# A change to a kernel

A Trainium2 kernel in raw Bass. Each change is traced through the code before it is run; then its result is given, and at the end why.

## The inputs

From the reference program:

~~~python
D_MODEL = 1024
BATCH = 1
SEQ = 256
DEPTH = 2
CHUNK = 64
N_A_LAYERS = DEPTH // 2
N_B_LAYERS = DEPTH - N_A_LAYERS
HEAD_DIM = 64
MIX_WIDTH = D_MODEL
MEM_HEADS = 4
MEM_WIDTH = MEM_HEADS * HEAD_DIM
MIXER_WIDTH = MIX_WIDTH - MEM_WIDTH
POOL_WINDOWS = (2, 4, 8, 16)
POOL_GROUPS = len(POOL_WINDOWS)
POOL_GROUP_WIDTH = MIXER_WIDTH // POOL_GROUPS
ATTN_HEADS = MIXER_WIDTH // HEAD_DIM
KV_HEADS = 4
GQA_GROUP = ATTN_HEADS // KV_HEADS
WINDOW = 128
WINDOW_CHUNKS = WINDOW // CHUNK
ROT_DIM = HEAD_DIM // 4
ROPE_THETA = 500000.0
D_FF = ((8 * D_MODEL // 3 + 127) // 128) * 128
N_MEM = 256
EPS = 1e-6
NEG_INF = -1e30
kernel_name = 'hybrid_pool_swa_sink_yoco_encoder'
_drawn_inputs = setup_inputs
def setup_inputs(seed: int = 0) -> dict:
    key = jax.random.key(seed)
    ks = jax.random.split(key, 26)
    def nrm(k, shape, fan_in):
        return jax.random.normal(k, shape, jnp.float32) * (fan_in ** -0.5)
    def gain(k, shape):
        return 1.0 + 0.05 * jax.random.normal(k, shape, jnp.float32)
    start = jax.random.randint(ks[2], (BATCH, 1), 0, 4096, dtype=jnp.int32) * CHUNK
    positions = (start + jnp.arange(SEQ, dtype=jnp.int32)[None, :]).astype(jnp.int32)
    return {
        'x': jax.random.normal(ks[0], (BATCH, SEQ, D_MODEL), jnp.float32),
        'mem': jax.random.normal(ks[1], (BATCH, N_MEM, D_MODEL), jnp.float32),
        'positions': positions,
        'ffn1_norm': gain(ks[3], (DEPTH, D_MODEL)),
        'ffn1_w_gate_up': nrm(ks[4], (DEPTH, D_MODEL, 2 * D_FF), D_MODEL),
        'ffn1_w_down': nrm(ks[5], (DEPTH, D_FF, D_MODEL), D_FF),
        'mix_norm': gain(ks[6], (DEPTH, D_MODEL)),
        'w_in': nrm(ks[7], (DEPTH, D_MODEL, MIX_WIDTH), D_MODEL),
        'w_out': nrm(ks[8], (DEPTH, MIX_WIDTH, D_MODEL), MIX_WIDTH),
        'pool_w': nrm(ks[9], (N_A_LAYERS, POOL_GROUPS, POOL_GROUP_WIDTH, POOL_GROUP_WIDTH), POOL_GROUP_WIDTH),
        'pool_scale': gain(ks[10], (N_A_LAYERS, MIXER_WIDTH)),
        'attn_q_norm': gain(ks[11], (N_B_LAYERS, HEAD_DIM)),
        'attn_sinks': 0.5 * jax.random.normal(ks[12], (N_B_LAYERS, ATTN_HEADS), jnp.float32),
        'kv_norm': gain(ks[13], (D_MODEL,)),
        'w_kv': nrm(ks[14], (D_MODEL, 2 * KV_HEADS * HEAD_DIM), D_MODEL),
        'k_norm': gain(ks[15], (HEAD_DIM,)),
        'mem_norm': gain(ks[16], (DEPTH, D_MODEL)),
        'w_mem_kv': nrm(ks[17], (DEPTH, D_MODEL, 2 * MEM_WIDTH), D_MODEL),
        'mem_q_norm': gain(ks[18], (DEPTH, HEAD_DIM)),
        'mem_k_norm': gain(ks[19], (DEPTH, HEAD_DIM)),
        'ffn2_norm': gain(ks[20], (DEPTH, D_MODEL)),
        'ffn2_w_gate_up': nrm(ks[21], (DEPTH, D_MODEL, 2 * D_FF), D_MODEL),
        'ffn2_w_down': nrm(ks[22], (DEPTH, D_FF, D_MODEL), D_FF),
    }
def setup_inputs(seed=0):
    import zlib
    import numpy as np
    out = dict(_drawn_inputs(seed))
    spreads = {}
    factors = {'attn_q_norm': 8.0,
     'attn_sinks': 8.0,
     'kv_norm': 7.912,
     'k_norm': 8.0,
     'mem_norm': 8.0,
     'mem_q_norm': 8.0,
     'mem_k_norm': 8.0}
    for name, (base, spread) in spreads.items():
        noise = np.random.default_rng([zlib.crc32(name.encode()), seed]).standard_normal(out[name].shape)
        drawn = base * np.exp(spread * noise) if base else spread * noise
        out[name] = __import__('jax').numpy.asarray(drawn.astype(out[name].dtype))
    for name, factor in factors.items():
        out[name] = (out[name] * factor).astype(out[name].dtype)
    return out
~~~

## The kernel

This version passes the check below. Parts that the changes do not touch are left out, as marked.

~~~python
from contextlib import ExitStack
import numpy as np
import concourse.bass as bass
from concourse import mybir
F32 = mybir.dt.float32
F32R = mybir.dt.float32r
I32 = mybir.dt.int32
ALU = mybir.AluOpType
ACT = mybir.ActivationFunctionType
AX = mybir.AxisListType
P = 128
D = 1024
S = 256
NT = S // P
KC = D // P
FF = ((8 * D // 3 + 127) // 128) * 128
FB = 256
STEPS = FF // FB
HD = 64
MIXER = 768
# ... lines 21 to 28 left out
CHUNK = 64
ROT = HD // 4
RH = ROT // 2
EPS = 1e-6
# ... lines 33 to 39 stand in the diff
TR_BANK = 6
KV_BANK = GU_BANK + 2
def two_pi_parts():
    a = np.floor(2 * np.pi * 2 ** 9) / 2 ** 9
# ... lines 44 to 81 left out
GAINS = 9
FIRST_GAINS = 2
WEIGHT_GAIN = {"mkv0": 2, "mkv1": 3}
# ... lines 85 to 91 stand in the diff
HEADNORMS = ["mk0", "mq0", "k1", "mk1", "qa1", "qm1"]
HEADSUMS = ["mk0", "mq0", "k1", ("qa1", 0), ("qa1", 1), "mk1", ("qm1", 0), ("qm1", 1)]
HEADREADY = ["k1", "mk1"]
HEADTS = [("mq0", 7, 1), ("mk1", 1, 3)]
# ... lines 96 to 98 left out
          ("band", 0, 0, 8, P), ("band", 1, 0, 8, P), ("band", 0, 8, 4, P), ("mem", 0, 0, MEMH, 2 * P),
          ("band", 1, 8, 4, P), ("mem", 1, 0, MEMH, 2 * P)]
LAYER_ROUNDS = [(0, 2), (2, 8)]
# ... lines 102 to 109 stand in the diff
EARLY = max(WINDOWS)
POOL_CHUNKS = MIXER // P
POOL_BANKS = ((4, 4), (5, 3), (1, 1), (0, 2))
# ... lines 113 to 116 left out
POOL_OUT_BANK = (SUM_BANK + 2, SUM_BANK, SUM_BANK + 3, GU_BANK + 1, SUM_BANK + 1, GU_BANK + 3)
SOFT = 1024
def shape_constants():
    ident = np.eye(P, dtype=np.float32)
# ... lines 121 to 132 left out
    return {
        "c_ident": ident,
# ... lines 135 to 139 left out
def encoder_kernel(nc, a, out):
    with ExitStack() as ctx:
        def sb(name, shape, dt=F32):
            return ctx.enter_context(nc.sbuf_tensor(name, shape, dt))
        def sem(name):
            return ctx.enter_context(nc.semaphore(name))
        ps = ctx.enter_context(nc.psum_tensor("ps", [P, 8, 512], F32))
# ... lines 147 to 157 left out
        both = sb("mainT", [P, KC, 2, S], F32R)
        tr_hi = {n: sb(f"{n}T_hi", [P, KC, S], F32R) for n in ("side", "y")}
        tr_lo = {n: sb(f"{n}T_lo", [P, KC, S], F32R) for n in ("side", "y")}
# ... lines 161 to 185 left out
        gain_rows = [pT[0:FIRST_GAINS * KC, 0, 0:P], pT[0:(GAINS - FIRST_GAINS) * KC, 0, P:2 * P]]
# ... lines 187 to 191 left out
        ident = sb("ident", [P, P])
# ... lines 193 to 214 left out
        warm = probs[:, 0, 0:256].bitcast(mybir.dt.bfloat16)
        gain_col = sb("gain_col", [P, FIRST_GAINS * KC + 2 * BLOCK])
        table_scratch = gain_col[:, FIRST_GAINS * KC + 2 * BLOCK - 1:]
        x_landed = [sem(f"x_landed{t}") for t in range(NT)]
# ... lines 219 to 229 left out
        first_landed = [sem(f"first_landed{k}") for k in range(KC)]
        first_x_landed = [sem(f"first_x_landed{t}") for t in range(NT)]
        second_x_landed = sem("second_x_landed")
# ... lines 233 to 238 stand in the diff
        hi_ready = [sem(f"hi_ready{s}") for s in range(SLOTS)]
        lo_ready = [sem(f"lo_ready{s}") for s in range(SLOTS)]
        weights_used = [sem(f"weights_used{s}") for s in range(SLOTS)]
        row_summed = sem("row_summed")
        row_scaled = sem("row_scaled")
        turned = [[sem(f"turned{t}{b}") for b in range(2)] for t in range(NT)]
        scaled = [[sem(f"scaled{t}{b}") for b in range(2)] for t in range(NT)]
        split_hi = [[sem(f"split_hi{t}{b}") for b in range(2)] for t in range(NT)]
        split_lo = [[sem(f"split_lo{t}{b}") for b in range(2)] for t in range(NT)]
# ... lines 248 to 260 left out
        h_ready = [[sem(f"h_ready{t}{b}") for b in range(2)] for t in range(NT)]
# ... lines 262 to 266 left out
        warm_ready = sem("warm_ready")
# ... lines 268 to 310 left out
        def sum_of(eng, r, t, b):
# ... lines 312 to 317 left out
            elif t == 0:
# ... lines 319 to 321 left out
        def half(w, b):
            return w[:, 2 * b:2 * b + 2, :]
        def split_no(name):
# ... lines 325 to 335 stand in the diff
            g = SPLIT_GAIN["H0"] * KC + k
            return gain_col[:, g:g + 1]
        def scaled_view(t, b):
            return z[:, t, b * 512:(b + 1) * 512].rearrange("p (k t) -> p k t", k=4)
        def row_scale(name, t):
            c = SUMS.index(name) * NT + t
            return row_rs[:, c:c + 1]
        def row_scaled_no(name, t):
            return SUMS.index(name) * NT + t + 1
# ... lines 345 to 349 left out
        def query_no(n, t):
            return QUERIES.index((n, t)) + 1
        def head_no(name):
            return HEADSUMS.index(name) + 1
        def turn_bank(name, t, b):
            return TURN_BANK.get((name, t, b), SUM_BANK + 2 * t + b)
        def turned_view(name, t, b):
            if name == "M":
                return mem_turned[b][:, :, t * P:(t + 1) * P]
            return ps[:, turn_bank(name, t, b), :].rearrange("p (k t) -> p k t", k=4)
# ... lines 360 to 362 left out
        def score_view(r):
            kind, t, h0, nh, width = ROUNDS[r]
            bank = ROUND_BANK[r]
            return ps[:, bank:bank + 2, 0:nh // 2 * width].rearrange("p w (q k) -> p w q k", k=width)
        def scale_view(r):
            kind, t, h0, nh, width = ROUNDS[r]
            if r < LAYER_ROUNDS[0][1]:
                return head_rs[:, HEADNORMS.index("mq0"), t * MEMH:(t + 1) * MEMH]
            if h0 == 0 and kind == "band":
                return head_rs[:, HEADNORMS.index("qa1"), 8 * t:8 * t + 8]
            first = 8 * t + (4 if kind == "mem" else 0)
            return head_rs[:, HEADNORMS.index("qm1"), first:first + 4]
# ... lines 375 to 396 left out
        def z_bank(l, t, n):
            return (SUM_BANK + t + 2 * (1 - n)) if l == 0 else (GU_BANK if n == 0 else SUM_BANK + 2) + t
# ... lines 399 to 401 left out
        def _(sp):
# ... lines 403 to 444 left out
            def load_x(t, b):
                sp.dma_start(h[:, t, b * 512:(b + 1) * 512],
                             x_dram[:, t, b * 512:(b + 1) * 512]).then_inc(x_landed[t], 16)
# ... lines 448 to 456 left out
            for k in range(4, KC):
# ... lines 458 to 484 left out
            for t, b in ((0, 0), (0, 1), (1, 0)):
                sp.wait_ge(h_ready[t][b], 6)
                sp.dma_start(out_dram[:, t, b * 512:(b + 1) * 512],
                             h[:, t, b * 512:(b + 1) * 512]).then_inc(out_landed, 16)
            for e in range(2):
                sp.wait_ge(h_ready[1][1], 6 + e)
                cols = slice(512 + e * 256, 512 + (e + 1) * 256)
                sp.dma_start(out_dram[:, 1, cols], h[:, 1, cols]).then_inc(out_landed, 16)
            sp.wait_ge(out_landed, 16 * (2 * NT + 1))
        @block.gpsimd
        def _(pool):
# ... lines 496 to 500 left out
            def row_roots(name):
                for t in range(NT):
                    c = SUMS.index(name) * NT + t
# ... lines 504 to 507 left out
            def head_roots(entry):
                name, t = (entry, None) if isinstance(entry, str) else entry
                x = HEADNORMS.index(name)
                cols = slice(0, 8) if t is None else slice(8 * t, 8 * t + 8)
                pool.wait_ge(head_summed, head_no(entry))
                share, eps = (1.0, EPS * HD) if "q" in name else (1.0 / HD, EPS)
# ... lines 514 to 520 stand in the diff
            nc.gpsimd.memset(head_gain_col[0:ROT, 4:5], 1.0).then_inc(ones_ready, 1)
            pool.wait_ge(ones_ready, 3)
            nc.gpsimd.memset(head_gain_col[HD:HD + ROT, 2:3], 1.0).then_inc(ones_ready, 1)
            nc.gpsimd.memset(head_gain_col[HD:HD + ROT, 4:5], 1.0).then_inc(ones_ready, 1)
# ... lines 525 to 556 left out
            for name, first, n in GAIN_ROWS[1:]:
                src = a[name].rearrange("l (k p) -> (l k) p", p=P) if n == 2 else a[name].rearrange("(k p) -> k p", p=P)
                row = (first - FIRST_GAINS) * KC
                pool.dma_start(gain_rows[1][row:row + n * KC, :], src).then_inc(gains_landed[1], 16)
            row_roots("H0")
            assert len(small) == SMALL_LOADS
            mem_tokens = a["mem"][0].rearrange("(i f) c -> f i c", f=BLOCK)
            for e in range((SMALL_LOADS + 3) // 4):
# ... lines 565 to 567 left out
                if e < KC // 2:
                    for k in (2 * e, 2 * e + 1):
                        for q in range(BLOCKS):
                            cols = slice(k * P + q * BLOCK, k * P + (q + 1) * BLOCK)
                            pool.dma_start(mem_blocks[q * BLOCK:(q + 1) * BLOCK, k, :].rearrange("f (i c) -> f i c", c=BLOCK),
                                           mem_tokens[:, :, cols]).then_inc(mem_blocks_landed, 16)
            row_roots("M")
            row_roots("H2")
# ... lines 576 to 587 left out
            row_roots("H3")
            row_roots("H45")
            head_roots("k1")
            pool.wait_ge(head_ready, HEADREADY.index("k1") + 1)
# ... lines 592 to 599 left out
            row_roots("H7")
# ... lines 601 to 605 left out
            row_roots("H8")
        @block.scalar
        def _(act):
            def high(stage, unit, j, halves=(0, 1), turn=0):
                s, c = unit
                landings = 32 if s == UNIT["ffn0", 1][0] else 0
                for b in halves:
# ... lines 613 to 617 left out
                    else:
                        for kk in (2 * b, 2 * b + 1):
                            g = WEIGHT_GAIN[stage] * KC + 4 * j + kk
                            ins = nc.scalar.activation(w_hi[s][:, kk, :], w_raw[s][:, kk, :], ACT.Copy,
                                                       scale=gain_col[:, g:g + 1])
                    ins.then_inc(hi_ready[s], 1)
            def high_first(k):
                s, _ = FIRST_UNIT[k // 4]
                act.wait_ge(first_landed[k], 16)
                nc.scalar.copy(w_hi[s][:, k % 4, :], w_raw[s][:, k % 4, :]).then_inc(hi_ready[s] if k % 2 else first_hi, 1)
# ... lines 628 to 637 left out
            def row_sum(name, t):
                src = ycat if name == "M" else h
                c = SUMS.index(name) * NT + t
                if name == "M":
                    act.wait_ge(mem_landed, 16)
                elif name == "H0":
                    act.wait_ge(first_x_landed[t], 16)
                    act.wait_ge(second_x_landed, 16)
                    act.wait_ge(x_landed[t], 16)
                else:
                    act.wait_ge(h_ready[t][0], STEP_OF[name])
                    act.wait_ge(h_ready[t][1], STEP_OF[name])
                if c > 0:
                    act.wait_ge(row_summed, c)
                nc.scalar.activation(squares, src[:, t, :], ACT.Square,
# ... lines 653 to 659 stand in the diff
                    src = turned_view(name, t, b)
                elif name == "Y1":
                    act.wait_ge(o_done, 2 * (LAYER_ROUNDS[1][0] + (t if b == 0 else 3 + 2 * t) + 1))
                    src = turned_view(name, t, b)
                else:
                    act.wait_ge(turned[t][b], turn_no(name))
                    src = turned_view(name, t, b)
                nc.scalar.copy(tr_hi[SPLIT_INTO.get(name, "main")][:, 4 * b:4 * b + 4, t * P:(t + 1) * P],
                               src).then_inc(split_hi[t][b], 1)
            def parts(f, c, fb):
                if fb == 0:
                    act.wait_ge(gu_done, f * STEPS + c + 1)
                elif isinstance(c, int) and (f, c) == (0, 0):
# ... lines 673 to 678 left out
                nc.scalar.copy(gate_up_f[:, :, fb, :],
                               ps[:, GU_BANK + 2 * fb:GU_BANK + 2 * fb + 2, S:2 * S]).then_inc(parts_copied, 1)
# ... lines 681 to 690 left out
            def gained(k, t):
                return nc.scalar.activation(tr_hi["main"][:, k, t * P:(t + 1) * P], first_turned_view(k, t), ACT.Copy,
                                            scale=first_gain(k))
            def split_first(k, t):
                act.wait_ge(first_turned[t], 1)
                gained(k, t).then_inc(first_x_hi, 1)
            def split_second(t):
# ... lines 698 to 703 stand in the diff
                e0 = f * STEPS
                def first_step():
                    if f == 0:
# ... lines 707 to 759 left out
                if FOLLOWING[name] is not None:
                    high_unit(FOLLOWING[name], 1)
                    into = "K45" if after == "H45" else after
# ... lines 763 to 768 left out
            def head_copy(y):
                name, bank, g = HEADTS[y]
# ... lines 771 to 774 left out
                src, dst = ps[:, bank, :], mqT if name == "mq0" else mkT
                nc.scalar.activation(dst[:, :, :].rearrange("p n t -> p (n t)"), src, ACT.Copy,
                                     scale=head_gain_col[:, g:g + 1]).then_inc(headT_ready, 1)
            def memory_key_copy():
                for landed in memory_keys_landed:
                    act.wait_ge(landed, 16 * BLOCKS * BLOCKS // 2)
                nc.scalar.activation(mkT[:, :, :].rearrange("p n (t c) -> p t n c", t=NT),
                                     memory_rows.rearrange("p (t n) c -> p t n c", t=NT), ACT.Copy,
                                     scale=head_gain_col[:, 0:1]).then_inc(headT_ready, 1)
            def key_copy():
                act.wait_ge(keys_landed, 16 * KVH * BLOCKS * BLOCKS)
                nc.scalar.activation(kT[:, :, :], key_rows, ACT.Copy, scale=head_gain_col[:, 2:3]).then_inc(headT_ready, 1)
            def query_copy(n, t):
                i = QUERIES.index((n, t))
# ... lines 789 to 791 left out
                if n == 0:
                    ins = nc.scalar.activation(dst, src, ACT.Copy, scale=head_gain_col[:, 4:5])
                else:
                    nc.scalar.activation(dst[:, 0:2, :], src[:, 0:2, :], ACT.Copy, scale=head_gain_col[:, 4:5])
                    ins = nc.scalar.activation(dst[:, 2:4, :], src[:, 2:4, :], ACT.Copy, scale=head_gain_col[:, 5:6])
                ins.then_inc(qT_ready, 1)
            def z_copy(l, n, t):
                norm = "H2" if l == 0 else "H7"
                done = Z_ORDER.index((l, n)) + 1
# ... lines 801 to 803 left out
                scale, src, cols = row_scale(norm, t), ps[:, z_bank(l, t, n), :], slice(n * 512, (n + 1) * 512)
                if l == 0 and n == 0:
                    ins = nc.scalar.activation(zp_hi[:, t, cols], src, ACT.Copy, scale=scale)
                elif l == 0:
                    nc.scalar.activation(z[:, t, MIXER:D], src[:, MIXER - 512:512], ACT.Copy, scale=scale)
                    ins = nc.scalar.activation(zp_hi[:, t, 512:MIXER], src[:, 0:MIXER - 512], ACT.Copy, scale=scale)
                else:
                    ins = nc.scalar.activation(z[:, t, cols], src, ACT.Copy, scale=scale)
                ins.then_inc(z_ready, 1)
            def query_squares(n, t):
                i = QUERIES.index((n, t))
# ... lines 815 to 819 left out
            def memory_high(t):
                act.wait_ge(o_done, 2 * (t + 1))
                nc.scalar.copy(tr_hi["y"][:, POOL_CHUNKS:KC, t * P:(t + 1) * P], memory_out(t)).then_inc(y_hi_ready, 1)
            def pool_high(i):
                k = POOL_OUT[i]
                act.wait_ge(pool_y_done, POOL_OUT_DONE[i])
                nc.scalar.activation(tr_hi["y"][:, k, :], pool_out(k), ACT.Copy,
                                     scale=pool_scale[:, k:k + 1]).then_inc(y_hi_ready, 1)
            def table_of(function):
                nc.scalar.activation(table_scratch[:, :], table_scratch[:, :], function)
            def exponentials(r):
# ... lines 831 to 836 left out
                for n, w, q, head in slots(r):
                    ins = nc.scalar.activation(probs_view(r)[:, n, :], score_view(r)[:, w, q, :], ACT.Exp,
                                               bias=neg_max[:, r % 2, n:n + 1], scale=scale_view(r)[:, head:head + 1],
# ... lines 840 to 842 left out
            act.dma_start(ident[:, :], a["c_ident"]).then_inc(ident_landed, 16)
# ... lines 844 to 847 left out
            nc.scalar.copy(gain_col[:, 0:FIRST_GAINS * KC], ps[:, TR_BANK, 0:FIRST_GAINS * KC]).then_inc(gains_ready, 1)
            act.wait_ge(gains_ready, 1)
            for k in range(2):
                split_first(k, 0)
                split_first(k, 1)
                high_first(k)
# ... lines 854 to 864 stand in the diff
            def sines():
                act.wait_ge(angle_ready, 1)
                nc.scalar.activation(rope[:, 6, :, :], rope[:, 4, :, :], ACT.Sin)
# ... lines 868 to 877 left out
            def attention_split_out(name, after):
                high_unit(name, 0, (0,))
                split("Y1", 1, 1)
# ... lines 881 to 890 left out
            ffn(0, "H0", "H2")
# ... lines 892 to 905 left out
            for i, (left, right) in enumerate(POOL_BANKS):
# ... lines 907 to 909 left out
                if left == right:
                    for c, rows in enumerate((slice(0, HD), slice(HD, P))):
                        nc.scalar.copy(pooledT[left][rows, :],
                                       ps[rows, SUM_BANK + i, c * S:(c + 1) * S]).then_inc(pooled_ready, 1)
                else:
                    place = POOL_PLACES.index(left)
                    nc.scalar.copy(pooled_first[:, place:place + 2, :],
                                   ps[:, SUM_BANK + i, :].rearrange("p (k t) -> p k t", k=2)).then_inc(pooled_ready, 1)
# ... lines 918 to 925 left out
            pool_split_out("ffn1", "H3")
            ffn(1, "H3", "H45", sines)
            high_unit("ffn2", 0)
            split("H45", 0, 0)
            split("H45", 1, 0)
            high_unit("ffn2", 1)
            split("H45", 0, 1)
            for t in range(NT):
                product_done(act, t, kv_done, 1, UNIT["kv", 1])
                act.wait_ge(row_scaled, row_scaled_no("H45", t))
                nc.scalar.activation(kv_sb[:, t, :], ps[:, KV_BANK + t, :], ACT.Copy,
                                     scale=row_scale("H45", t)).then_inc(kv_ready, 1)
            split("H45", 1, 1)
            ffn(2, "H45", "H7")
# ... lines 940 to 961 left out
            split("Y1", 0, 0)
            query_squares(1, 1)
            split("Y1", 1, 0)
# ... lines 965 to 971 left out
            split("Y1", 0, 1)
# ... lines 973 to 977 left out
            attention_split_out("ffn3", "H8")
            ffn(3, "H8", None)
        @block.vector
        def _(dve):
# ... lines 982 to 986 left out
            def low(stage, unit, j, halves=(0, 1), turn=0):
                s, c = unit
                for b in halves:
# ... lines 990 to 993 left out
                    else:
                        for kk in (2 * b, 2 * b + 1):
                            g = WEIGHT_GAIN[stage] * KC + 4 * j + kk
# ... lines 997 to 1010 left out
            def scale(name, t, b):
                g = SPLIT_GAIN[name] * KC + 4 * b
                dve.wait_ge(turned[t][b], turn_no(name))
                if name == "H45":
                    dve.wait_ge(split_lo[t][b], split_no("K45"))
                    dve.wait_ge(split_hi[t][b], split_no("K45"))
                nc.vector.tensor_tensor(scaled_view(t, b), turned_view(name, t, b),
                                        gain_col[:, g:g + 4].unsqueeze(2).to_broadcast([P, 4, P]),
                                        ALU.mult).then_inc(scaled[t][b], 1)
            def split(name, t, b):
                dest = SPLIT_INTO.get(name, "main")
                hi = tr_hi[dest][:, 4 * b:4 * b + 4, t * P:(t + 1) * P]
                lo = tr_lo[dest][:, 4 * b:4 * b + 4, t * P:(t + 1) * P]
                dve.wait_ge(split_hi[t][b], split_no(name))
                nc.vector.tensor_tensor(lo, scaled_view(t, b) if name in SCALES else turned_view(name, t, b),
                                        hi.bitcast(F32), ALU.subtract).then_inc(split_lo[t][b], 1)
            def gained(k, t):
                return nc.vector.scalar_tensor_tensor(
                    out=tr_lo["main"][:, k, t * P:(t + 1) * P], in0=first_turned_view(k, t), scalar=first_gain(k),
                    in1=tr_hi["main"][:, k, t * P:(t + 1) * P].bitcast(F32), op0=ALU.mult, op1=ALU.subtract)
            def split_first(k, t):
                dve.wait_ge(first_x_hi, first_quarter_no(k, t))
                gained(k, t).then_inc(first_x_lo, 1)
            def split_second(t):
# ... lines 1035 to 1040 stand in the diff
            def mem_turns():
                dve.wait_ge(mem_blocks_landed, 16 * KC * BLOCKS)
                for b in range(2):
                    nc.vector.transpose(mem_turned[b].rearrange("p k t -> p (k t)"),
# ... lines 1045 to 1048 left out
            def scale_rows(norm):
                first = SUMS.index(norm) * NT
# ... lines 1051 to 1060 left out
            def gain_columns():
                dve.wait_ge(gains_landed[1], 16 * (len(GAIN_ROWS) - 1))
                for r in range(2):
                    for i in range(BLOCKS):
                        c = FIRST_GAINS * KC + r * BLOCK
# ... lines 1066 to 1068 left out
            def adds(f, c, fb):
                bank = GU_BANK + 2 * fb
                n = (f * STEPS + c) * 2 + (fb + 1)
                dve.wait_ge(parts_copied, n)
                nc.vector.tensor_tensor(silu_g[:, fb, :], ps[:, bank, 0:S], silu_g[:, fb, :],
                                        ALU.add).then_inc(gate_summed, 1)
                nc.vector.tensor_tensor(act_f[:, fb, :], ps[:, bank + 1, 0:S], act_f[:, fb, :],
# ... lines 1076 to 1095 left out
            def residual(r, norm, t, b):
# ... lines 1097 to 1102 left out
                nc.vector.scalar_tensor_tensor(out=part, in0=ps[:, SUM_BANK + 2 * t + b, :], scalar=weight, in1=part,
                                               op0=ALU.mult, op1=ALU.add).then_inc(h_ready[t][b], 1)
            def ffn(f, norm, after, behind=None):
                name = f"ffn{f}"
                gate = UNIT[name, "gate"]
                r = SUM_STAGES.index(name)
# ... lines 1109 to 1168 left out
                if after is None:
# ... lines 1170 to 1176 left out
                    for e in range(2):
                        dve.wait_ge(last_done, e + 1)
                        part = h[:, 1, 512 + e * 256:512 + (e + 1) * 256]
                        nc.vector.scalar_tensor_tensor(out=part, in0=ps[:, GU_BANK + e, 0:256],
                                                       scalar=row_scale(norm, 1), in1=part,
                                                       op0=ALU.mult, op1=ALU.add).then_inc(h_ready[1][1], 1)
# ... lines 1183 to 1203 left out
            def head_sums(name):
# ... lines 1205 to 1209 left out
                nc.vector.tensor_reduce(head_ss[:, HEADNORMS.index(name), 0:n], sq, AX.X, ALU.add).then_inc(head_summed, 1)
# ... lines 1211 to 1315 left out
            def pool_split_out(name, after):
                r = SUM_STAGES.index("out0")
# ... lines 1318 to 1320 left out
                scale(after, 0, 0)
# ... lines 1322 to 1324 left out
                scale(after, 1, 0)
                residual(r, None, 0, 1)
                split(after, 1, 0)
                scale(after, 0, 1)
# ... lines 1329 to 1332 left out
            def attention_split_out(name, after):
                r = SUM_STAGES.index("out1")
                residual(r, None, 0, 0)
                low_unit(name, 0, (0,))
                split("Y1", 1, 1)
                low_unit(name, 0, (1,))
                residual(r, None, 0, 1)
                scale(after, 0, 0)
# ... lines 1341 to 1343 left out
                scale(after, 0, 1)
                residual(r, None, 1, 1)
                low_unit(name, 1, (0,))
# ... lines 1347 to 1352 stand in the diff
                split_first(k, 1)
                low_first(k)
# ... lines 1355 to 1367 stand in the diff
            def pooled_share():
                i = POOL_BANKS.index((SWAPPED, SWAPPED))
                dve.wait_ge(pooled_done, i + 1)
                nc.vector.tensor_copy(pooledT[SWAPPED][HD:P, :], ps[0:HD, SUM_BANK + i, 0:S])
                link(nc.vector.tensor_copy(pooledT[SWAPPED][0:HD, :], ps[HD:P, SUM_BANK + i, S:2 * S]))
# ... lines 1373 to 1378 left out
            def memory_low(t):
                cols = slice(t * P, (t + 1) * P)
                dve.wait_ge(y_hi_ready, t + 1)
                nc.vector.tensor_tensor(tr_lo["y"][:, POOL_CHUNKS:KC, cols], memory_out(t),
                                        tr_hi["y"][:, POOL_CHUNKS:KC, cols].bitcast(F32),
# ... lines 1384 to 1390 left out
            def pool_low(n, t):
                cols = slice(0, 512) if n == 0 else slice(512, MIXER)
                dve.wait_ge(row_scaled, row_scaled_no("H2", t))
                dve.wait_ge(z_ready, Z_ORDER.index((0, n)) * NT + t + 1)
                nc.vector.scalar_tensor_tensor(out=zp_lo[:, t, cols], in0=ps[:, z_bank(0, t, n), 0:cols.stop - cols.start],
                                               scalar=row_scale("H2", t), in1=zp_hi[:, t, cols].bitcast(F32),
                                               op0=ALU.mult, op1=ALU.subtract).then_inc(pool_lo_ready, 1)
            low_unit("z0b", 0)
            mkv0 = (mkv_sb, mkv_done, mkv_ready, 0, "mkv0", "M", GU_BANK)
# ... lines 1400 to 1430 left out
            pool_split_out("ffn1", "H3")
            ffn(1, "H3", "H45", rope_tables)
            scale("H45", 0, 0)
            scale("H45", 1, 0)
            low_unit("ffn2", 0, (0,))
            split("H45", 0, 0)
            split("H45", 1, 0)
            low_unit("ffn2", 0, (1,))
            scale("H45", 0, 1)
            scale("H45", 1, 1)
            low_unit("ffn2", 1, (0,))
            split("H45", 0, 1)
            split("H45", 1, 1)
# ... lines 1444 to 1453 left out
            ffn(2, "H45", "H7", keys)
# ... lines 1455 to 1461 left out
            mkv1 = (mkv_sb, mkv_done, mkv_ready, NT, "mkv1", "M", SUM_BANK)
# ... lines 1463 to 1478 left out
            split("Y1", 0, 0)
# ... lines 1480 to 1484 left out
            split("Y1", 1, 0)
# ... lines 1486 to 1490 left out
            split("Y1", 0, 1)
# ... lines 1492 to 1496 left out
            attention_split_out("ffn3", "H8")
            ffn(3, "H8", None)
        @block.tensor
        def _(pe):
            def turn(name, src, t, b):
                for k in range(4):
                    c = (4 * b + k) * P
                    mm = pe.transpose(ps[:, turn_bank(name, t, b), k * P:(k + 1) * P], src[:, t, c:c + P], ident[:, :])
                mm.then_inc(turned[t][b], 1)
            def turn_first(t, part):
                pe.wait_ge(first_x_landed[t] if part == 0 else second_x_landed, 16)
                if part == 1:
                    pe.wait_ge(first_x_lo, first_quarter_no(1, NT - 1))
                for kk in range(2):
# ... lines 1511 to 1521 stand in the diff
            def long_product(units, k, fb, j, tokens=slice(0, S), start=False, stop=False):
                cols = slice(j * FB + fb * P, j * FB + (fb + 1) * P)
                return pe.matmul(gate_sums(fb, j)[:, :, tokens], w_hi[units[k // 4][0]][:, k % 4, cols],
                                 both[:, k, :, tokens], start=start, stop=stop)
            def short_product(units, k, fb, j, tokens=slice(0, S)):
                cols = slice(j * FB + fb * P, j * FB + (fb + 1) * P)
                return pe.matmul(gate_sums(fb, j)[:, 0, tokens], w_lo[units[k // 4][0]][:, k % 4, cols],
# ... lines 1529 to 1541 left out
                return mm
            def first_high(k, blocks):
                s, _ = FIRST_UNIT[k // 4]
                if blocks[0] == 0:
# ... lines 1546 to 1552 stand in the diff
                    else:
                        pe.wait_ge(first_hi, k // 2 + 1)
                for fb in blocks:
                    for j in range(2):
                        cols = slice(j * FB + fb * P, j * FB + (fb + 1) * P)
                        pe.matmul(ps[:, GU_BANK + 2 * fb + j, :], w_hi[s][:, k % 4, cols],
                                  both[:, k, :, :].rearrange("p c t -> p (c t)"), start=k == 0, stop=False)
            def first_low(k, blocks):
                s, _ = FIRST_UNIT[k // 4]
                if blocks[0] == 0:
                    if k % 2:
                        pe.wait_ge(lo_ready[s], k % 4 // 2 + 1)
                    else:
                        pe.wait_ge(first_lo, k // 2 + 1)
                for fb in blocks:
                    for j in range(2):
                        cols = slice(j * FB + fb * P, j * FB + (fb + 1) * P)
                        mm = pe.matmul(ps[:, GU_BANK + 2 * fb + j, 0:S], w_lo[s][:, k % 4, cols], both[:, k, 0, :],
                                       start=False, stop=k == KC - 1)
                if blocks[-1] == 1 and k % 2 == 1:
                    mm.then_inc(weights_used[s], 1)
                if blocks == (0,) and k == KC - 1:
                    mm.then_inc(gu_done, 1)
            def first_piece(k, blocks):
                first_high(k, blocks)
                first_low(k, blocks)
            def first_step():
                first_piece(0, (0, 1))
# ... lines 1581 to 1593 stand in the diff
            def three(dst, x_hi, x_lo, wh, wl, start, stop):
                pe.matmul(dst, x_hi, wh, start=start, stop=False)
                pe.matmul(dst, x_hi, wl, start=False, stop=False)
                return pe.matmul(dst, x_lo, wh, start=False, stop=stop)
            def product(units, turn, t, dst, src, split_name, wait_src, hook=None, chunks=range(KC), first=0):
                for k in chunks:
# ... lines 1600 to 1603 left out
                    if wait_src and kk == 0:
                        pe.wait_ge(split_lo[t][k // 4], split_no(split_name))
                    if t == 0 and kk % 2 == 0:
                        pe.wait_ge(lo_ready[s], (c + turn) * 2 + (kk // 2 + 1))
                    mm = three(dst, tr_hi[src][:, k, t * P:(t + 1) * P], tr_lo[src][:, k, t * P:(t + 1) * P],
                               w_hi[s][:, kk, :], w_lo[s][:, kk, :], k == first, k == KC - 1)
# ... lines 1610 to 1612 left out
            def projection(name, src, split_name, bank, done, t, hook=None):
                mm = product((UNIT[name, 0], UNIT[name, 1]), 0, t, ps[:, bank, :], src, split_name, True, hook)
                if t == 0:
                    mm.then_inc(done, 1)
            def late_tile(name):
                def hook(k):
                    if k == 3:
                        turn_h(name, 1, 0)
                        turn_h(name, 1, 1)
                return hook
            def ffn(f, norm, after, first_hook=None):
# ... lines 1624 to 1626 left out
                def gate_up_low(c, chunks=tuple(range(KC))):
                    if not isinstance(c, int) or c > 0:
                        pe.wait_ge(up_summed, (c0 + c) * 2 - 1)
                    for i, k in enumerate(chunks):
# ... lines 1631 to 1636 left out
                        elif i == 1:
# ... lines 1638 to 1640 left out
                        elif i < KC - 1:
# ... lines 1642 to 1651 left out
                def gate_up_high(c, chunks=tuple(range(KC))):
# ... lines 1653 to 1664 left out
                def first_gate_up(hook):
# ... lines 1666 to 1669 left out
                    for t in range(NT):
                        pe.wait_ge(split_lo[t][0], split_no(norm))
# ... lines 1672 to 1682 left out
                    for t in range(NT):
                        pe.wait_ge(split_lo[t][1], split_no(norm))
# ... lines 1685 to 1721 left out
                def last_halves():
                    s, _ = UNIT[name, "end"]
                    for e in range(2):
                        cols = slice(e * 256, (e + 1) * 256)
# ... lines 1726 to 1759 left out
            def turn_heads(y):
                name, bank, _ = HEADTS[y]
# ... lines 1762 to 1764 left out
                else:
                    pe.wait_ge(head_ready, HEADREADY.index(name) + 1)
# ... lines 1767 to 1865 left out
            def pooled():
                pe.wait_ge(band_ready, 3)
                reach = P + EARLY
                for i, (left, right) in enumerate(POOL_BANKS):
                    if left == right:
                        pe.wait_ge(pool_lo_ready, NT if i == 0 else 2 * NT)
                        pair = left // 3
                        dst = ps[:, SUM_BANK + i, :].rearrange("p (g t) -> p g t", g=2)
                        near, far = band0_r[pair], band1_r[:, 2 * pair:2 * pair + 2, :]
                        cols = slice(left * P, (left + 1) * P)
                        pe.matmul(dst, zp_hi[:, 0, cols], near, start=True, stop=False)
                        pe.matmul(dst[:, :, 0:reach], zp_lo[:, 0, cols], near[:, :, 0:reach], start=False, stop=False)
                        pe.matmul(dst[:, :, P:S], zp_hi[:, 1, cols], far, start=False, stop=False)
                        mm = pe.matmul(dst[:, :, P:S], zp_lo[:, 1, cols], far, start=False, stop=True)
                    else:
                        for c, k in enumerate((left, right)):
                            pe.wait_ge(pool_lo_ready, NT if k == 5 else 2 * NT)
                            g = k * P // GW
                            dst = ps[:, SUM_BANK + i, c * S:(c + 1) * S]
                            near, far = band0_r[g // 2][:, g % 2, :], band1_r[:, g, :]
                            cols = slice(k * P, (k + 1) * P)
                            pe.matmul(dst, zp_hi[:, 0, cols], near, start=True, stop=False)
                            pe.matmul(dst[:, 0:reach], zp_lo[:, 0, cols], near[:, 0:reach], start=False, stop=False)
                            pe.matmul(dst[:, P:S], zp_hi[:, 1, cols], far, start=False, stop=False)
                            mm = pe.matmul(dst[:, P:S], zp_lo[:, 1, cols], far, start=False, stop=True)
                    mm.then_inc(pooled_done, 1)
            def pool_products():
                low, high, everything = slice(0, HD), slice(HD, P), slice(0, P)
                def part(k, rows, cols, dst, start=False, stop=False):
                    return pe.matmul(dst, pool_w[rows, k, cols], pooledT[k][rows, :], start=start, stop=stop)
# ... lines 1896 to 1912 left out
            def out_part(l, t, n, j, hook=None, chunks=None):
                mm = product(column_units(f"out{l}", n), 0, t, ps[:, SUM_BANK + 2 * t + n, :], "y", f"Y{l}", l == 1, hook,
# ... lines 1915 to 1917 left out
            def turning(after, **at):
                def hook(k):
                    for where, (t, b) in at.items():
                        if k == int(where[1:]):
                            turn_h(after, t, b)
# ... lines 1923 to 1933 left out
            def end_tile(name):
                def hook(k):
                    if k == 3:
# ... lines 1937 to 1951 stand in the diff
            projection("mkv0", "side", "M", GU_BANK, mkv_done, 0, late_tile("H2"))
            projection("mkv0", "side", "M", GU_BANK + 1, mkv_done, 1)
            z0b = ("z0b", "main", "H2")
# ... lines 1955 to 1965 left out
            z0a = ("z0a", "main", "H2")
# ... lines 1967 to 1974 left out
            def first_chunks(k):
# ... lines 1976 to 1978 left out
                pe.wait_ge(y_lo_ready, NT + POOL_OUT.index(k) + 1)
# ... lines 1980 to 1984 left out
            pool_out_ends("H3")
            ffn(1, "H3", "H45", end_tile("H3"))
            projection("kv", "y", "K45", KV_BANK, kv_done, 0, late_tile("H45"))
            projection("kv", "y", "K45", KV_BANK + 1, kv_done, 1)
            ffn(2, "H45", "H7")
            def first_queries(k):
# ... lines 1991 to 1993 left out
                elif k == 6:
# ... lines 1995 to 2001 left out
            def second_turns(k):
                if k == 0:
                    turn_probs(2)
                elif k == 4:
                    turn_probs(3)
                    turn_heads(1)
                elif k == 6:
                    pe.wait_ge(headT_ready, 4)
                    turn_query(1, 0)
            z1a, z1b = ("z1a", "main", "H7"), ("z1b", "main", "H7")
            mkv1 = ("mkv1", "side", "M")
            projection(*z1a, z_bank(1, 0, 0), z_done, 0, late_tile("H7"))
            projection(*z1a, z_bank(1, 1, 0), z_done, 1)
            projection(*mkv1, SUM_BANK, mkv_done, 0, first_queries)
            projection(*mkv1, SUM_BANK + 1, mkv_done, 1, first_scores)
# ... lines 2017 to 2049 left out
            pe.wait_ge(split_lo[0][1], split_no("Y1"))
            out_part(1, 1, 1, 0)
            attention_out_ends("H8", end_00, end_01)
            ffn(3, "H8", None, end_tile("H8"))
# ... lines 2054 to 2071 left out
~~~

## The check

Each version is built for the chip and then run in the instruction-level simulator with its race detector on. The run must end, and the outputs must be finite and agree with the reference within bounds. A version can fail by a data race, a semaphore race, a deadlock, NaN or inf, wrong values, a read of memory that it has not written, or a refusal by the build. The simulator fills memory that was never written with NaN and refuses most reads of bytes that still belong to an earlier tile. The race detector takes semaphore waits and drains, with what follows from them, as order. Queue order serves between TensorE's matmuls and transposes, except in the row-tile case below; on another engine it does not order a compute instruction's write after an earlier compute instruction's read, whatever the distance. It also counts as data races, when nothing orders them, two engines on one PSUM bank and 32-partition quadrant, reads included; two matmuls from different row tiles of one tiling mode into one bank and quadrant; and two Pool instructions in which different Q7 cores both read or both write the same 16 partitions, the cores being counted from each operand's start partition. A wait on an engine's compute instruction covers its earlier compute instructions. Most reads of SBUF or PSUM bytes last written under another tensor's name are refused, padding included.

## Change 1, to the kernel above

~~~diff
--- before.py
+++ after.py
@@ -33,7 +33,7 @@
 NEG_INF = -1e30
 SM_SCALE = HD ** -0.5
 SLOTS = 3
-WARM_PRODUCTS = (6, 4)
+WARM_PRODUCTS = (5, 3)
 MAGIC = 1.5 * 2.0 ** 23
 SUM_BANK = 0
 GU_BANK = 4
@@ -85,7 +85,7 @@
 SPLIT_GAIN = {"H0": 0, "H45": 1, "H2": 4, "H7": 5, "H3": 6, "H8": 7, "K45": 8}
 SUMS = ["H0", "M", "H2", "H3", "H45", "H7", "H8"]
 TURNS = ["H0", "H2", "H3", "H45", "H7", "H8"]
-SCALES = ["H0", "H2", "H3", "K45", "H45", "H7", "H8"]
+SCALES = ["H2", "H3", "K45", "H45", "H7", "H8"]
 SPLITS = ["H0", "M", "H2", "H3", "K45", "H45", "H7", "Y1", "H8"]
 SPLIT_INTO = {"M": "side", "Y1": "y", "K45": "y"}
 STEP_OF = {"H0": 0, "H2": 1, "H3": 2, "H45": 3, "H7": 4, "H8": 5}
@@ -102,8 +102,7 @@
 ACT_COPIED = (2, 5, 6, 7)
 Z_ORDER = [(0, 1), (0, 0), (1, 0), (1, 1)]
 ROUND_BANK = (6, 4, 4, 6, 4, 6, 4, 6)
-TURN_BANK = {("H0", 0, 1): 0, ("H0", 1, 1): 2,
-          ("Y1", 0, 0): 0, ("Y1", 0, 1): 3, ("Y1", 1, 0): 2, ("Y1", 1, 1): 7}
+TURN_BANK = {("Y1", 0, 0): 0, ("Y1", 0, 1): 3, ("Y1", 1, 0): 2, ("Y1", 1, 1): 7}
 SMALL_LOADS = 31
 BLOCK = 32
 BLOCKS = P // BLOCK
@@ -233,6 +232,9 @@
         first_turned = [sem(f"first_turned{t}") for t in range(NT)]
         first_x_hi = sem("first_x_hi")
         first_x_lo = sem("first_x_lo")
+        late_turned = sem("late_turned")
+        late_x_hi = sem("late_x_hi")
+        late_x_lo = sem("late_x_lo")
         first_hi = sem("first_hi")
         first_lo = sem("first_lo")
         raw_landed = [[sem(f"raw_landed{s}{b}") for b in range(2)] for s in range(SLOTS)]
@@ -325,11 +327,11 @@
             return SPLITS.index(name) + 1
         def turn_no(name):
             return TURNS.index("H45" if name == "K45" else name) + 1
-        def scale_no(name, t, b):
-            return SCALES.index(name) + 1 - (b == 0)
+        def scale_no(name):
+            return SCALES.index(name) + 1
         def first_turned_view(k, t):
-            bank = 2 * t + (k if k < 2 else 1)
-            return ps[:, SUM_BANK + bank, k * P:(k + 1) * P]
+            bank = 2 * t + (0, 1, 1, 1, 0, 0, 1, 1)[k]
+            return ps[:, SUM_BANK + bank, k % 4 * P:(k % 4 + 1) * P]
         def first_quarter_no(k, t):
             return NT * k + t + 1
         def first_gain(k):
@@ -514,7 +516,6 @@
                 link(nc.gpsimd.tensor_scalar(head_ms[:, x, cols], head_ss[:, x, cols], share, eps, ALU.mult, ALU.add))
                 nc.gpsimd.tensor_tensor(head_rs[:, x, cols], head_ms[:, x, cols], minus_half[:, 0:8],
                                         ALU.pow).then_inc(head_scaled, 1)
-            nc.gpsimd.memset(warm[:, :], 0.0).then_inc(warm_ready, 1)
             link(nc.gpsimd.memset(minus_half[:, :], -0.5))
             nc.gpsimd.memset(table_scratch[:, :], 0.0).then_inc(ones_ready, 1)
             nc.gpsimd.memset(head_gain_col[0:ROT, 2:3], 1.0).then_inc(ones_ready, 1)
@@ -653,7 +654,7 @@
                                      accum_out=row_ss[:, c:c + 1]).then_inc(row_summed, 1)
             def split(name, t, b):
                 if name in SCALES:
-                    act.wait_ge(scaled[t][b], scale_no(name, t, b))
+                    act.wait_ge(scaled[t][b], scale_no(name))
                     src = scaled_view(t, b)
                 elif name == "M":
                     act.wait_ge(mem_blocks_turned, b + 1)
@@ -698,6 +699,14 @@
                 act.wait_ge(turned[t][0], turn_no("H0"))
                 gained(2, t)
                 gained(3, t).then_inc(split_hi[t][0], 1)
+            def split_third(t):
+                act.wait_ge(late_turned, t + 1)
+                gained(4, t)
+                gained(5, t).then_inc(late_x_hi, 1)
+            def split_fourth(t):
+                act.wait_ge(turned[t][1], turn_no("H0"))
+                gained(6, t)
+                gained(7, t).then_inc(split_hi[t][1], 1)
             def ffn(f, norm, after, behind=None):
                 name = f"ffn{f}"
                 gate = UNIT[name, "gate"]
@@ -854,11 +863,15 @@
             split_second(0)
             split_second(1)
             high_first(2)
+            split_third(0)
             high_first(3)
-            split("H0", 0, 1)
-            split("H0", 1, 1)
-            for k in range(4, KC):
-                high_first(k)
+            split_third(1)
+            high_first(4)
+            high_first(5)
+            split_fourth(0)
+            split_fourth(1)
+            high_first(6)
+            high_first(7)
             row_sum("H0", 0)
             high("ffn0", UNIT["ffn0", 1], 1, (0,), turn=1)
             row_sum("H0", 1)
@@ -1035,6 +1048,14 @@
                 dve.wait_ge(split_hi[t][0], split_no("H0"))
                 gained(2, t)
                 gained(3, t).then_inc(split_lo[t][0], 1)
+            def split_third(t):
+                dve.wait_ge(late_x_hi, t + 1)
+                gained(4, t)
+                gained(5, t).then_inc(late_x_lo, 1)
+            def split_fourth(t):
+                dve.wait_ge(split_hi[t][1], split_no("H0"))
+                gained(6, t)
+                gained(7, t).then_inc(split_lo[t][1], 1)
             def scaled_split(name, t, b):
                 scale(name, t, b)
                 split(name, t, b)
@@ -1347,6 +1368,7 @@
                 split(after, 0, 1)
                 scaled_split(after, 1, 1)
                 low_unit(name, 1, (1,))
+            nc.vector.memset(warm[:, :], 0.0).then_inc(warm_ready, 1)
             dve.wait_ge(gains_ready, 1)
             for k in range(2):
                 split_first(k, 0)
@@ -1355,13 +1377,13 @@
             split_second(0)
             split_second(1)
             low_first(2)
-            scale("H0", 0, 1)
-            scale("H0", 1, 1)
+            split_third(0)
             low_first(3)
-            split("H0", 0, 1)
-            split("H0", 1, 1)
+            split_third(1)
             low_first(4)
             low_first(5)
+            split_fourth(0)
+            split_fourth(1)
             low_first(6)
             low_first(7)
             ffn(0, "H0", "H2", gain_columns)
@@ -1511,11 +1533,13 @@
                     k = 2 * part + kk
                     mm = pe.transpose(first_turned_view(k, t), h[:, t, k * P:(k + 1) * P], ident[:, :])
                 mm.then_inc(first_turned[t] if part == 0 else turned[t][0], 1)
+            def turn_late(t, part):
+                pe.wait_ge(x_landed[t], 16)
+                for k in (4 + 2 * part, 5 + 2 * part):
+                    mm = pe.transpose(first_turned_view(k, t), h[:, t, k * P:(k + 1) * P], ident[:, :])
+                mm.then_inc(late_turned if part == 0 else turned[t][1], 1)
             def turn_h(name, t, b):
-                if name == "H0":
-                    pe.wait_ge(x_landed[t], 16)
-                else:
-                    pe.wait_ge(h_ready[t][b], STEP_OF[name])
+                pe.wait_ge(h_ready[t][b], STEP_OF[name])
                 turn(name, h, t, b)
             def gate_sums(fb, j):
                 return ps[:, GU_BANK + 2 * fb + j, :].rearrange("p (c t) -> p c t", c=2)
@@ -1546,7 +1570,9 @@
                     for t in range(NT):
                         if k < 2:
                             pe.wait_ge(first_x_lo, first_quarter_no(k, t))
-                        elif k in (2, 4):
+                        elif k == 4:
+                            pe.wait_ge(late_x_lo, t + 1)
+                        elif k in (2, 6):
                             pe.wait_ge(split_lo[t][k // 4], split_no("H0"))
                     if k % 2:
                         pe.wait_ge(hi_ready[s], k % 4 // 2 + 1)
@@ -1581,13 +1607,13 @@
                 turn_first(0, 1)
                 turn_first(1, 1)
                 first_piece(1, (0, 1))
-                turn_h("H0", 0, 1)
-                turn_h("H0", 1, 1)
+                turn_late(0, 0)
                 first_piece(2, (0, 1))
-                first_high(3, (0, 1))
-                first_high(4, (0, 1))
-                first_low(3, (0, 1))
-                first_low(4, (0, 1))
+                turn_late(1, 0)
+                turn_late(0, 1)
+                turn_late(1, 1)
+                first_piece(3, (0, 1))
+                first_piece(4, (0, 1))
                 for fb in range(2):
                     for k in range(5, KC):
                         first_piece(k, (fb,))
@@ -1937,15 +1963,16 @@
                         turn_h(name, 1, 1)
                 return hook
             pe.wait_ge(warm_ready, 1)
-            def keep_warm(n):
+            def keep_warm(n, cols=512):
                 for _ in range(n):
-                    pe.matmul(ps[:, GU_BANK, :], warm[:, 0:P], warm[:, :], start=True, stop=True)
+                    pe.matmul(ps[:, GU_BANK, 0:cols], warm[:, 0:P], warm[:, 0:cols], start=True, stop=True)
             keep_warm(WARM_PRODUCTS[0])
+            keep_warm(1, 256)
             pe.wait_ge(ident_landed, 16)
+            turn_first(0, 0)
             pe.wait_ge(gains_landed[0], 16)
             pe.transpose(ps[:, TR_BANK, 0:FIRST_GAINS * KC], gain_rows[0],
                          ident[0:FIRST_GAINS * KC, 0:FIRST_GAINS * KC]).then_inc(gains_turned, 1)
-            turn_first(0, 0)
             turn_first(1, 0)
             keep_warm(WARM_PRODUCTS[1])
             ffn(0, "H0", "H2")
~~~

### Trace

1. The hunks in order.
- `WARM_PRODUCTS` becomes (5, 3): warm matmuls into bank 4.
- `SCALES` loses "H0"; `scale_no` drops `t, b` and the `- (b == 0)` term; its caller follows. Semaphores `scaled[t][b]`.
- `TURN_BANK` loses the H0 entries.
- New semaphores `late_turned`, `late_x_hi`, `late_x_lo`.
- `first_turned_view` covers k = 0..7: bank `2*t + (0,1,1,1,0,0,1,1)[k]`, column block `k % 4`.
- The `warm` memset moves from Pool to DVE; `warm_ready`.
- ACT and DVE gain `split_third` (k = 4, 5) and `split_fourth` (k = 6, 7); their opening order changes.
- PE gains `turn_late`; `turn_h` loses the H0 branch; `first_high` waits at k = 4 and 6 change; `first_step` is reordered.
- `keep_warm(1, 256)` is added; `turn_first(0, 0)` moves ahead of the gains transpose.

2. Bank map, t = 0 (t = 1 adds 2 to each bank). Bank 0: k0 in columns 0:128, k4 in 0:128, k5 in 128:256. Bank 1: k1 in 128:256, k2 in 256:384, k3 in 384:512, k6 in 256:384, k7 in 384:512. For k < 4 the view equals the old one. So k4 overwrites k0, k6 overwrites k2, k7 overwrites k3. Every transpose writes all 128 partitions, so all four quadrants of a bank are touched.

3. Semaphore counts. Old `scaled[t][1]` had one H0 increment, from `scale("H0", t, 1)`; `scaled[t][0]` had none. Old `scale_no("H2")` gave 2 for b = 1 and 1 for b = 0. Now neither has an H0 increment and `scale_no("H2")` = 1, H3 2, K45 3, H8 6, which matches. `turned[t][1]` still gets one H0 increment (`turn_late(t, 1)`), so `turn_no("H2")` = 2 holds. `split_hi[t][1]` and `split_lo[t][1]` each get one from `split_fourth`, as `split_no("H0")` = 1 needs. `late_turned` rises 1, 2 from PE in matmul order; `late_x_hi` and `late_x_lo` each have a single incrementing engine, in order t = 0, 1. The counts agree.

4. PE order in `first_step`: piece 0, `turn_first(0,1)`, `turn_first(1,1)`, piece 1, `turn_late(0,0)`, piece 2, `turn_late(1,0)`, `turn_late(0,1)`, `turn_late(1,1)`, piece 3, piece 4, then k = 5..7 per fb.

5. Is bank 0 free when `turn_late(0,0)` writes k4, k5? Its readers are ACT and DVE `gained(0, 0)`. `first_high(0)` waits `first_x_lo >= first_quarter_no(0, t)` = 1, 2. DVE's `split_first(0,0)` waited `first_x_hi >= 1`, so the ACT read is covered too. Bank 2 (k0, t = 1) is covered by the value 2 before `turn_late(1,0)`. Both overwrites are ordered.

6. Are banks 1 and 3 free when `turn_late(t,1)` writes k6, k7 over k2, k3? Piece 2 comes first, and `elif k in (2, 6): pe.wait_ge(split_lo[t][k // 4], split_no("H0"))` waits `split_lo[t][0] >= 1` for both t. That increment sits on DVE `gained(3, t)`, which covers `gained(2, t)` and the earlier k1 reads; DVE waited `split_hi[t][0] >= 1`, covering ACT's k1..k3 reads. That wait orders the overwrite.

7. Two engines on one bank at once? Bank 0: PE writes k4, k5, increments `late_turned` to 1; ACT `split_third(0)` waits for 1; DVE waits `late_x_hi >= 1`, after both ACT reads. While they read bank 0, PE writes banks 4..7, 2, 1, 3 only. Bank 2: ACT waits `late_turned >= 2`; PE then writes banks 1, 3. Bank 1: ACT waits `turned[0][1] >= 1`, DVE waits `split_hi[0][1] >= 1`; PE is on bank 3 or 4..7. Bank 3 is the same with t = 1. ACT and DVE do share time, on different banks: ACT on bank 2 while DVE is on bank 0, ACT on 3 while DVE is on 1. ACT's read of bank 0 follows DVE's older k0 read through PE: step 5's wait, then `late_turned`. Banks 1 and 3 follow by step 6's wait and `turned[t][1]`.

8. Do the matmuls wait for `both[:, k]`? k = 3: covered by the k = 2 wait. k = 4: `late_x_lo >= 1`, then `>= 2`, incremented on `gained(5, t)`, so k = 5 is covered, and the hi halves through `late_x_hi`. k = 6: `6 // 4` = 1, `split_lo[t][1] >= 1`, met in the fb = 0 pass (`blocks[0] == 0`), on `gained(7, t)`; k = 7 and the fb = 1 pass come after it. Later PE writes into banks 0..3 come after these waits in the PE stream, so all H0 reads of those banks are finished. `first_gain(k)` reads `gain_col[:, 0..7]`, inside the 16 columns written before `gains_ready`, on which both engines wait.

9. Source of the late transposes: `h[:, t, 512:1024]`. `turn_late` waits `x_landed[t] >= 16`, the same value the removed branch used for these columns, and `row_sum("H0")` also uses 16 beside `first_x_landed` and `second_x_landed` for the first 512 columns. The calls of `load_x` are left out.

10. Can the waits cycle? Piece 2 needs `split_second` (needs `turn_first(t,1)`, already issued), `high_first(2)` and `low_first(2)`, all ahead of `split_third(0)`. Piece 3 needs `high_first(3)`, behind ACT `split_third(0)` (`late_turned >= 1`, issued), and `low_first(3)`, behind DVE `split_third(0)`. Piece 4 needs `split_third(1)` (`late_turned >= 2`, issued before piece 3). Piece 5 needs `high_first(5)`, `low_first(5)`. Piece 6 needs `split_fourth` (turns issued) and `high_first(6)`. `high_first` waits only on `first_landed[k]`; the body of `low_first` is left out. No printed wait points at later PE work.

11. PSUM written-bits in banks 4..7. k = 0 has `start=True`, one group per bank. The new order high 3, low 3, high 4, low 4 only permutes additions. The late transposes go to banks 0..3 and overwrite there. All warm matmuls come before piece 0. The sums are unchanged, and the gain is now applied through the same `gained` pair as for k < 4.

12. The `warm` memset. `warm` is 256 fp32 columns of `probs` viewed as 512 bf16, an SBUF operand legal for DVE, under the same name. PE waits `warm_ready >= 1` before the first read. `keep_warm(1, 256)` reads `warm[:, 0:256]` and writes 256 columns of bank 4, within bounds. The next DVE instruction is `gained(0,0)`, on other memory. The removed Pool line carried no wait; `link(memset(minus_half))` now leads that queue. The body of `link` is left out. The first later writers of the `warm` columns of `probs` are ACT exponentials, behind PE score matmuls that follow the warm reads.

13. The moved `turn_first(0,0)`. It stays after `pe.wait_ge(ident_landed, 16)` and has its own `first_x_landed[0]` wait. It writes banks 0, 1; the gains transpose writes bank 6. ACT waits `gains_ready` before `split_first`, and piece 0 into bank 6 waits `first_x_lo`, which follows ACT's copy out of bank 6.

14. Removed writes and waits. `scale("H0", t, 1)` wrote `z[:, t, 512:1024]`; the next reader through `scaled_view` is `split("H2")`, after `scale("H2")` writes it. Its `turned` wait on DVE is replaced by `split_hi[t][1]`, which follows ACT's `turned[t][1]` wait.

15. Forecast. No printed line shows an unordered access, a count mismatch or a cycle. The riskiest new access is `turn_late(t, 1)` overwriting k2, k3 in banks 1 and 3; it is closed by `pe.wait_ge(split_lo[t][k // 4], split_no("H0"))` at k = 2. The residual risk lies in left-out lines (`low_first`, `link`, the f == 0 branches of `ffn`). The version is expected to pass.

Verdict before the run: it passes the check (chance of passing: 88 in 100).

### Result

The version passed the check. It also gave the right result on a Trainium2 chip.

## Why change 1 passed

A near version failed with a data race:

~~~text
PsumBankConflict: PSUM bank conflict (core 0): DVE READ(ps) and the earlier Activation READ(ps) both use PSUM bank 0, partitions 0-31, and nothing orders them: the earlier instruction is Activation instruction #19 and engine DVE is only synchronized with Activation instructions through #17.
Prior Instruction I-1017 : ACT Activation out=[dt.float32r@mainT_set+3584:[[4096, 128], [1, 128]]] in=[dt.float32@ps_set+384:[[4096, 128], [1, 128]], 0, dt.float32@gain_col_set+7:[[80, 128], [1, 1]], 0] func=ActivationFunctionType.Copy  update:S[split_hi01]++1
[cut]
~~~

From that version to this one (the hunks that bear on the fault; 4 others are left out):

~~~diff
--- before.py
+++ after.py
@@ -103,6 +103,5 @@
 Z_ORDER = [(0, 1), (0, 0), (1, 0), (1, 1)]
 ROUND_BANK = (6, 4, 4, 6, 4, 6, 4, 6)
-TURN_BANK = {("H0", 0, 1): 0, ("H0", 1, 1): 2,
-          ("Y1", 0, 0): 0, ("Y1", 0, 1): 3, ("Y1", 1, 0): 2, ("Y1", 1, 1): 7}
+TURN_BANK = {("Y1", 0, 0): 0, ("Y1", 0, 1): 3, ("Y1", 1, 0): 2, ("Y1", 1, 1): 7}
 SMALL_LOADS = 31
 BLOCK = 32
@@ -331,5 +331,5 @@
             return SCALES.index(name) + 1
         def first_turned_view(k, t):
-            bank = 2 * t + (k if k < 2 else 1) if k < 4 else turn_bank("H0", t, 1)
+            bank = 2 * t + (0, 1, 1, 1, 0, 0, 1, 1)[k]
             return ps[:, SUM_BANK + bank, k % 4 * P:(k % 4 + 1) * P]
         def first_quarter_no(k, t):
@@ -701,8 +701,9 @@
                 gained(3, t).then_inc(split_hi[t][0], 1)
             def split_third(t):
-                act.wait_ge(turned[t][1], turn_no("H0"))
+                act.wait_ge(late_turned, t + 1)
                 gained(4, t)
                 gained(5, t).then_inc(late_x_hi, 1)
             def split_fourth(t):
+                act.wait_ge(turned[t][1], turn_no("H0"))
                 gained(6, t)
                 gained(7, t).then_inc(split_hi[t][1], 1)
@@ -864,11 +865,12 @@
             high_first(2)
             split_third(0)
-            split_fourth(0)
             high_first(3)
             split_third(1)
             high_first(4)
+            high_first(5)
+            split_fourth(0)
             split_fourth(1)
-            for k in range(5, KC):
-                high_first(k)
+            high_first(6)
+            high_first(7)
             row_sum("H0", 0)
             high("ffn0", UNIT["ffn0", 1], 1, (0,), turn=1)
~~~

The rule is in the message and in the Trainium skill, "PSUM — Partial Sum Buffer": two engines on one bank and quadrant collide, reads included.

In the near version, chunks k = 4..7 all went to `turn_bank("H0", t, 1)`, bank 0 for t = 0. I-1017 is ACT's `gained(7, 0)`: `ps_set+384` is column block 3, `gain_col_set+7` is k = 7, `mainT_set+3584` is 7 × 512, and it increments `split_hi01`. DVE was synchronized through #17, likely `gained(5, 0)`, which increments `late_x_hi`. The DVE reader is likely `gained(4, 0)`, behind `dve.wait_ge(late_x_hi, t + 1)`; that wait does not cover ACT's k = 6, 7.

That DVE wait stands unchanged here, and no printed wait orders ACT's `split_fourth(t)` after DVE's `split_third(t)`. The line that keeps it right is `bank = 2 * t + (0, 1, 1, 1, 0, 0, 1, 1)[k]`: k = 4, 5 lie in bank 2t and k = 6, 7 in bank 2t + 1, so each of these DVE waits covers every ACT read of H0 chunks in its bank. The price is that k = 6, 7 overwrite k = 2, 3, which the `split_lo[t][0]` wait at k = 2 in `first_high` orders. For k = 4..7 the original kernel had DVE read the banks in `scale` and ACT read `scaled_view` instead of PSUM. The new ACT order with the old map: not run.

The trace in hindsight. Steps 2 and 7 decided it: the bank map, then each bank's ACT and DVE readers with their waits. Step 7's list of overlaps omits the pair that broke the near version: ACT's `split_fourth(0)`, here on bank 1, beside DVE's `split_third(0)` on bank 0. Step 15 ranked the overwrite of k2, k3 as riskiest instead.

Resting on left-out lines or a guess: step 9 (`load_x` calls), 10 (`low_first`), 11 (transposes overwrite; their flag is not printed), 12 (`link`, later writers of `probs`), 14 (next reader of `z`). The pass settles these for the check; the chip run gave right values.

To carry over. When a two-engine read of a PSUM result is split into finer handoffs, check for each handoff that the second engine's wait covers all of the first engine's reads of that bank and quadrant, or that its remaining reads wait for the second engine or lie in another bank or quadrant; disjoint columns do not help.
